# Expert phase: a small Pool instruction takes the place of the repeated semaphore waits ahead of the indirect gathers and scatters

A Trainium2 kernel in raw Bass, reviewed for correctness before it was run.

## The reference

~~~python
import math
import jax, jax.numpy as jnp
from jax import lax
import numpy as np
D_MODEL = 1024
BATCH = 1
SEQ = 2048
DEPTH = 1
DEC_BATCH = 1
DEC_SEQ = 256
PAST_LEN = 128
D_MIX = D_MODEL
D_HYENA = D_MIX // 2
HYENA_GROUPS = 8
HYENA_ORDER = 2
SHORT_CONV = 3
FILTER_BANDS = 16
FILTER_EMB = 1 + 2 * FILTER_BANDS
FILTER_HIDDEN = 64
N_DIR = 2
DECAY_MIN = -math.log(1e-2) / 1.5
DECAY_MAX = -math.log(1e-2) / 0.3
DECAY_SHIFT = 0.05
N_HEADS = 8
QK_NOPE = 64
QK_ROPE = 32
QK_HEAD = QK_NOPE + QK_ROPE
V_HEAD = 64
D_ATTN = N_HEADS * V_HEAD
Q_LORA = 256
KV_LORA = 128
ROPE_THETA = 10000.0
Q_BLOCK = 128
N_EXPERTS = 16
EC_CAPACITY = 2
D_EXPERT = 512
EPS = 1e-6
COL_HYENA = (HYENA_ORDER + 1) * D_HYENA
COL_Q = COL_HYENA + Q_LORA
COL_KV = COL_Q + KV_LORA
D_IN = COL_KV + QK_ROPE
kernel_name = "hymba_hyena_mla_ec_encoder"
def rms_norm(x, g):
    xf = x.astype(jnp.float32)
    y = xf * lax.rsqrt(jnp.mean(xf * xf, axis=-1, keepdims=True) + EPS)
    return (y * g.astype(jnp.float32)).astype(x.dtype)
def short_conv(u, w, b):
    L = u.shape[1]
    up = jnp.pad(u, ((0, 0), (1, 1), (0, 0)))
    return up[:, :L] * w[0] + up[:, 1:L + 1] * w[1] + up[:, 2:] * w[2] + b
def hyena_filters(L, w1, b1, w2, b2, w3, freq, decay):
    f32 = jnp.float32
    t_idx = jnp.arange(L, dtype=f32)[:, None]
    t = t_idx / (L - 1)
    bands = jnp.linspace(1e-4, FILTER_BANDS - 1, FILTER_BANDS, dtype=f32)
    ang = 2.0 * math.pi * bands * t_idx / L
    feats = jnp.concatenate([t, jnp.cos(ang), -jnp.sin(ang)], axis=-1)
    fr = freq.astype(f32)
    h = jnp.sin(fr * (feats @ w1.astype(f32) + b1.astype(f32)))
    h = jnp.sin(fr * (h @ w2.astype(f32) + b2.astype(f32)))
    h = (h @ w3.astype(f32)).reshape(L, N_DIR, HYENA_ORDER, D_HYENA)
    window = jnp.exp(-t[:, :, None, None] * decay.astype(f32)) + DECAY_SHIFT
    h = h * window
    k = jnp.concatenate([h[:, 0],
                         jnp.zeros((1, HYENA_ORDER, D_HYENA), f32),
                         h[:0:-1, 1]], axis=0)
    k = k / jnp.sum(jnp.abs(k), axis=0, keepdims=True)
    return jnp.fft.rfft(k, axis=0)
def fft_conv(z, kf, bias):
    L = z.shape[1]
    zf32 = z.astype(jnp.float32)
    zf = jnp.fft.rfft(zf32, n=2 * L, axis=1)
    y = jnp.fft.irfft(zf * kf, n=2 * L, axis=1)[:, :L]
    return y + zf32 * bias.astype(jnp.float32)
def hyena_mixer(u, conv_w, conv_b, w1, b1, w2, b2, w3, freq, decay, bias):
    L = u.shape[1]
    uc = short_conv(u, conv_w, conv_b)
    v, x1, x2 = jnp.split(uc, HYENA_ORDER + 1, axis=-1)
    kf = hyena_filters(L, w1, b1, w2, b2, w3, freq, decay)
    z = x1.astype(jnp.float32) * fft_conv(v, kf[:, 0], bias[0])
    z = x2.astype(jnp.float32) * fft_conv(z, kf[:, 1], bias[1])
    return z.astype(u.dtype)
def rope(x, cos, sin):
    x1, x2 = jnp.split(x, 2, axis=-1)
    return x * cos + jnp.concatenate([-x2, x1], axis=-1) * sin
def mla_mixer(cq, ckv, krope, q_a_norm, w_uq, kv_a_norm, w_ukv, q_norm, k_norm):
    f32 = jnp.float32
    B, L, _ = cq.shape
    q = (rms_norm(cq, q_a_norm) @ w_uq).reshape(B, L, N_HEADS, QK_HEAD)
    kv = (rms_norm(ckv, kv_a_norm) @ w_ukv).reshape(B, L, N_HEADS, QK_NOPE + V_HEAD)
    k_nope, v = kv[..., :QK_NOPE], kv[..., QK_NOPE:]
    k = jnp.concatenate([k_nope, jnp.broadcast_to(krope[:, :, None, :], (B, L, N_HEADS, QK_ROPE))], axis=-1)
    q = rms_norm(q, q_norm).astype(f32)
    k = rms_norm(k, k_norm).astype(f32)
    pos = jnp.arange(L, dtype=f32)
    inv_freq = ROPE_THETA ** (-jnp.arange(0, QK_ROPE, 2, dtype=f32) / QK_ROPE)
    ang = pos[:, None] * inv_freq
    ang = jnp.concatenate([ang, ang], axis=-1)[:, None, :]
    cos, sin = jnp.cos(ang), jnp.sin(ang)
    q = jnp.concatenate([q[..., :QK_NOPE], rope(q[..., QK_NOPE:], cos, sin)], axis=-1) * (QK_HEAD ** -0.5)
    k = jnp.concatenate([k[..., :QK_NOPE], rope(k[..., QK_NOPE:], cos, sin)], axis=-1)
    v = v.astype(f32)
    qb = q.reshape(B, L // Q_BLOCK, Q_BLOCK, N_HEADS, QK_HEAD).transpose(1, 0, 2, 3, 4)
    def attend(q_blk):
        s = jnp.einsum('bqhd,bkhd->bhqk', q_blk, k)
        p = jax.nn.softmax(s, axis=-1)
        return jnp.einsum('bhqk,bkhd->bqhd', p, v)
    o = lax.map(attend, qb)
    return o.transpose(1, 0, 2, 3, 4).reshape(B, L, D_ATTN).astype(cq.dtype)
def ec_moe(x, w_router, w_gate, w_up, w_down):
    B, L, D = x.shape
    N = B * L
    cap = max(1, EC_CAPACITY * N // N_EXPERTS)
    xt = x.reshape(N, D)
    aff = jax.nn.softmax((xt @ w_router).astype(jnp.float32), axis=-1)
    gates, idx = lax.top_k(aff.T, cap)
    xs = xt[idx]
    h = jax.nn.silu(jnp.einsum('ecd,edf->ecf', xs, w_gate)) * jnp.einsum('ecd,edf->ecf', xs, w_up)
    y = jnp.einsum('ecf,efd->ecd', h, w_down) * gates[..., None].astype(x.dtype)
    out = jnp.zeros((N, D), x.dtype).at[idx.reshape(-1)].add(y.reshape(-1, D).astype(x.dtype))
    return out.reshape(B, L, D)
def setup_inputs(seed: int = 0) -> dict:
    key = jax.random.key(seed)
    ks = jax.random.split(key, 32)
    f32 = jnp.float32
    def nrm(k, shape, scale):
        return jax.random.normal(k, shape, f32) * scale
    def gain(k, shape):
        return 1.0 + 0.05 * jax.random.normal(k, shape, f32)
    return {
        "x_prompt": nrm(ks[0], (BATCH, SEQ, D_MODEL), 1.0),
        "x_sample": nrm(ks[1], (DEC_BATCH, DEC_SEQ, D_MODEL), 1.0),
        "attn_norm": gain(ks[2], (DEPTH, D_MODEL)),
        "w_in": nrm(ks[3], (DEPTH, D_MODEL, D_IN), D_MODEL ** -0.5),
        "conv_w": nrm(ks[4], (DEPTH, SHORT_CONV, COL_HYENA), SHORT_CONV ** -0.5),
        "conv_b": nrm(ks[5], (DEPTH, COL_HYENA), 0.02),
        "filt_w1": nrm(ks[6], (DEPTH, FILTER_EMB, FILTER_HIDDEN), FILTER_EMB ** -0.5),
        "filt_b1": nrm(ks[7], (DEPTH, FILTER_HIDDEN), 0.02),
        "filt_w2": nrm(ks[8], (DEPTH, FILTER_HIDDEN, FILTER_HIDDEN), FILTER_HIDDEN ** -0.5),
        "filt_b2": nrm(ks[9], (DEPTH, FILTER_HIDDEN), 0.02),
        "filt_w3": nrm(ks[10], (DEPTH, FILTER_HIDDEN, N_DIR * HYENA_ORDER * D_HYENA), FILTER_HIDDEN ** -0.5),
        "filt_freq": gain(ks[11], (DEPTH, FILTER_HIDDEN)),
        "filt_decay": jax.random.uniform(ks[12], (DEPTH, N_DIR, HYENA_ORDER, D_HYENA), f32, DECAY_MIN, DECAY_MAX),
        "hyena_bias": nrm(ks[13], (DEPTH, HYENA_ORDER, D_HYENA), 1.0),
        "q_a_norm": gain(ks[14], (DEPTH, Q_LORA)),
        "w_uq": nrm(ks[15], (DEPTH, Q_LORA, N_HEADS * QK_HEAD), Q_LORA ** -0.5),
        "kv_a_norm": gain(ks[16], (DEPTH, KV_LORA)),
        "w_ukv": nrm(ks[17], (DEPTH, KV_LORA, N_HEADS * (QK_NOPE + V_HEAD)), KV_LORA ** -0.5),
        "q_norm": gain(ks[18], (DEPTH, QK_HEAD)),
        "k_norm": gain(ks[19], (DEPTH, QK_HEAD)),
        "out_norm": gain(ks[20], (DEPTH, D_MIX)),
        "w_out": nrm(ks[21], (DEPTH, D_MIX, D_MODEL), D_MIX ** -0.5),
        "mlp_norm": gain(ks[22], (DEPTH, D_MODEL)),
        "w_router": nrm(ks[23], (DEPTH, D_MODEL, N_EXPERTS), D_MODEL ** -0.5),
        "w_gate": nrm(ks[24], (DEPTH, N_EXPERTS, D_MODEL, D_EXPERT), D_MODEL ** -0.5),
        "w_up": nrm(ks[25], (DEPTH, N_EXPERTS, D_MODEL, D_EXPERT), D_MODEL ** -0.5),
        "w_down": nrm(ks[26], (DEPTH, N_EXPERTS, D_EXPERT, D_MODEL), D_EXPERT ** -0.5),
    }
def reference(x_prompt, x_sample, attn_norm, w_in, conv_w, conv_b, filt_w1, filt_b1, filt_w2, filt_b2,
              filt_w3, filt_freq, filt_decay, hyena_bias, q_a_norm, w_uq, kv_a_norm, w_ukv, q_norm, k_norm,
              out_norm, w_out, mlp_norm, w_router, w_gate, w_up, w_down):
    def trunk(x):
        B, L, _ = x.shape
        for l in range(DEPTH):
            u = rms_norm(x, attn_norm[l]) @ w_in[l]
            y_h = hyena_mixer(u[..., :COL_HYENA], conv_w[l], conv_b[l], filt_w1[l], filt_b1[l],
                              filt_w2[l], filt_b2[l], filt_w3[l], filt_freq[l], filt_decay[l], hyena_bias[l])
            y_a = mla_mixer(u[..., COL_HYENA:COL_Q], u[..., COL_Q:COL_KV], u[..., COL_KV:],
                            q_a_norm[l], w_uq[l], kv_a_norm[l], w_ukv[l], q_norm[l], k_norm[l])
            y = jnp.concatenate([y_h, y_a], axis=-1).reshape(B, L, 2, D_MIX // 2)
            y = rms_norm(y, out_norm[l].reshape(2, D_MIX // 2)).reshape(B, L, D_MIX)
            x = x + y @ w_out[l]
            x = x + ec_moe(rms_norm(x, mlp_norm[l]), w_router[l], w_gate[l], w_up[l], w_down[l])
        return x
    y_prompt = trunk(x_prompt)
    y_sample = trunk(x_sample)
    return (y_prompt, y_sample)
_drawn_inputs = setup_inputs
def setup_inputs(seed=0):
    import zlib
    import numpy as np
    out = dict(_drawn_inputs(seed))
    spreads = {}
    factors = {'filt_b1': 8.0, 'filt_b2': 8.0, 'filt_freq': 8.0, 'filt_decay': 28.685, 'mlp_norm': 2.821}
    for name, (base, spread) in spreads.items():
        noise = np.random.default_rng([zlib.crc32(name.encode()), seed]).standard_normal(out[name].shape)
        drawn = base * np.exp(spread * noise) if base else spread * noise
        out[name] = __import__('jax').numpy.asarray(drawn.astype(out[name].dtype))
    for name, factor in factors.items():
        out[name] = (out[name] * factor).astype(out[name].dtype)
    return out
~~~

## The kernel before

This version passed the check below.

Parts that the change does not touch are left out, as marked.

~~~python
import math
from contextlib import ExitStack
import numpy as np
import concourse.bass as bass
from concourse import mybir
F32, BF16, I32, U32 = mybir.dt.float32, mybir.dt.bfloat16, mybir.dt.int32, mybir.dt.uint32
ALU = mybir.AluOpType
ACT = mybir.ActivationFunctionType
AX = mybir.AxisListType
P = 128
D = 1024
KD = D // P
GROUPS = (2048, 256)
T = sum(GROUPS)
NT = T // P
NTP = GROUPS[0] // P
DH = 512
CH = 3 * DH
QL, KVL, RD = 256, 128, 32
CM = QL + KVL + RD
NH, ND, QH, VH = 8, 64, 96, 64
E_N, FE = 16, 512
FEAT, FH = 33, 64
N2 = 64
EPS = 1e-6
U_OFF = (1, GROUPS[0] + 3)
U_ROWS = T + 4
CAPS = tuple(2 * n // E_N for n in GROUPS)
def dft_tables(L):
    N = 2 * L
    N1, T1 = N // N2, L // N2
    J = P // T1
# ... lines 33 to 70 left out
def token_order(L):
    T1 = L // N2
    J = P // T1
# ... lines 74 to 107 left out
def semaphores(nc, ctx, prefix):
# ... lines 109 to 111 left out
    def sem(name):
        taken.append(nc.alloc_semaphore(prefix + name))
        return taken[-1]
    return sem
def project(nc, io):
    with ExitStack() as ctx:
        def sb(name, shape, dt=F32):
            return ctx.enter_context(nc.sbuf_tensor(name, shape, dt))
# ... lines 120 to 134 left out
        pT = ctx.enter_context(nc.psum_tensor("pj_pT", [P, KD, P], F32))
        pU = [ctx.enter_context(nc.psum_tensor(f"pj_pU{c}", [P, 512], F32)) for c in range(4)]
# ... lines 137 to 179 left out
        def _(pool):
# ... lines 181 to 187 left out
            def root(t, b):
                pool.wait_ge(squared, t + 1)
                if not early(t):
                    pool.wait_ge(normed, t - 1)
                pool.tensor_tensor(mse[:, b:b + 1], ms[:, b:b + 1], eps[:, 0:1], ALU.add).then_inc(with_eps, 1)
                pool.wait_ge(with_eps, t + 1)
                pool.tensor_tensor(rstd[:, b:b + 1], mse[:, b:b + 1], mhalf[:, 0:1], ALU.pow).then_inc(have_rstd, 1)
# ... lines 195 to 275 left out
def latent(nc, io):
    H2 = 2 * NH
    with ExitStack() as ctx:
        def sb(name, shape, dt=F32):
            return ctx.enter_context(nc.sbuf_tensor(name, shape, dt))
# ... lines 281 to 306 left out
        pT = ctx.enter_context(nc.psum_tensor("lt_pT", [P, 512], F32))
        pQ = ctx.enter_context(nc.psum_tensor("lt_pQ", [P, 1024], F32))
        pK = ctx.enter_context(nc.psum_tensor("lt_pK", [P, NH, ND + VH], F32))
        pH = [ctx.enter_context(nc.psum_tensor(f"lt_pH{b}", [P, 4, P], F32)) for b in range(2)]
# ... lines 311 to 319 left out
        WTS = 16 * 8
# ... lines 321 to 349 left out
        def _(pool):
# ... lines 351 to 353 left out
            def front(t, b):
                pool.wait_ge(squared, 2 * t + 2)
                if not early(t):
                    pool.wait_ge(c_normed, 2 * t - 2)
                pool.tensor_tensor(mse[:, b, :], ms[:, b, :], eps[:, 0:2], ALU.add).then_inc(with_eps, 1)
                pool.wait_ge(with_eps, t + 1)
                pool.tensor_tensor(rc[:, b, :], mse[:, b, :], mhalf[:, 0:2], ALU.pow).then_inc(have_rc, 1)
            def back(t, b):
                pool.wait_ge(summed, t + 1)
                pool.tensor_tensor(sse[:, :], ss[:, :], eps[:, :], ALU.add).then_inc(with_eps2, 1)
                pool.wait_ge(with_eps2, t + 1)
                if not (isinstance(t, int) and t == 0):
# ... lines 366 to 452 left out
        def _(dve):
# ... lines 454 to 467 left out
            def back(t, b):
# ... lines 469 to 472 left out
                if not (isinstance(t, int) and t == 0):
                    dve.wait_ge(with_eps2, t)
                dve.tensor_reduce(ss[:, :], sq[:, :, :], AX.X, ALU.add).then_inc(summed, 1)
                dve.wait_ge(have_rh, t + 1)
                dve.tensor_tensor(x, x, rh[:, :].unsqueeze(2).to_broadcast([P, H2, QH]), ALU.mult).then_inc(chain, 1)
# ... lines 478 to 487 left out
                dve.wait_ge(chain, 6 * t + 6)
                dve.tensor_tensor(turn, ra[:, :, :], rb[:, :, :], ALU.add).then_inc(roped, 1)
            pipelined(dve, front, back)
def attend(nc, io):
    for g in range(2):
        attend_group(nc, io, g)
def attend_group(nc, io, g):
    L = GROUPS[g]
    g0 = sum(GROUPS[:g])
    QB = min(512, L)
    NQ, KT, QT = L // QB, L // P, L // P
    NS = NQ * KT
    MC = min(1024, L)
    MS = L // MC
    SLOTS = QT * MS
    TQ = QB // P
# ... lines 504 to 506 left out
    VW = P
    with ExitStack() as ctx:
        def sb(name, shape, dt=F32):
            return ctx.enter_context(nc.sbuf_tensor(f"at{g}_{name}", shape, dt))
        def ps(name, shape):
            return ctx.enter_context(nc.psum_tensor(f"at{g}_{name}", shape, F32))
# ... lines 513 to 695 left out
TWO_PI = (6.28125, 0.0019340515136718750, 2 * math.pi - 6.28125 - 0.0019340515136718750)
ROUND = 1.5 * 2.0 ** 23
PI_BELOW = 3.1415925
# ... lines 699 to 701 left out
def hyena_group(nc, io, g):
    L = GROUPS[g]
    T1 = L // N2
    J = P // T1
    NI = N2 // J
    N1 = 2 * T1
    with ExitStack() as ctx:
        def sb(name, shape, dt=F32):
            return ctx.enter_context(nc.sbuf_tensor(f"hy{g}_{name}", shape, dt))
# ... lines 711 to 732 left out
def filter_features(nc, io, s):
    g, L = s["g"], s["L"]
    C = min(512, L)
    with ExitStack() as ctx:
        def sb(name, shape):
            return ctx.enter_context(nc.sbuf_tensor(f"ff{g}_{name}", shape, F32))
# ... lines 739 to 744 left out
        pA = ctx.enter_context(nc.psum_tensor(f"ff{g}_pA", [FH, L], F32))
        loaded, made, chain, sines, masked = sem("loaded"), sem("made"), sem("chain"), sem("sines"), sem("masked")
        layers = ((w1, feats, b1, h1), (w2, h1, b2, s["h2T"]))
        STEPS = 7
# ... lines 749 to 766 left out
        def _(dve):
            dve.memset(s["ones"][:, :], 1.0)
            for n, (_, _, b, out) in enumerate(layers):
                dve.wait_ge(made, n + 1)
                if n:
                    dve.wait_ge(sines, n)
                dve.tensor_scalar(arg[:, :], pA[:, :], b[:, 0:1], fr[:, 0:1], ALU.add, ALU.mult).then_inc(chain, 1)
                dve.wait_ge(chain, STEPS * n + 1)
                dve.tensor_scalar(turns[:, :], arg[:, :], 1 / (2 * math.pi), ROUND, ALU.mult, ALU.add).then_inc(chain, 1)
                dve.wait_ge(chain, STEPS * n + 2)
                dve.tensor_scalar(turns[:, :], turns[:, :], ROUND, None, ALU.subtract).then_inc(chain, 1)
                for m, part in enumerate(TWO_PI):
                    dve.wait_ge(chain, STEPS * n + 3 + m)
                    dve.scalar_tensor_tensor(arg[:, :], turns[:, :], -part, arg[:, :], ALU.mult, ALU.add).then_inc(chain, 1)
                dve.wait_ge(chain, STEPS * n + 6)
                dve.tensor_scalar(arg[:, :], arg[:, :], PI_BELOW, -PI_BELOW, ALU.min, ALU.max).then_inc(chain, 1)
# ... lines 783 to 790 left out
def short_convolution(nc, io, s):
    g, L, NI, J = s["g"], s["L"], s["NI"], s["J"]
    with ExitStack() as ctx:
        def sb(name, shape):
            return ctx.enter_context(nc.sbuf_tensor(f"sc{g}_{name}", shape, F32))
        sem = semaphores(nc, ctx, f"sc{g}_")
        PARTS = s["PARTS"]
# ... lines 798 to 836 left out
        def _(dve):
            dve.wait_ge(wts, 64)
            def step(i, b, more):
# ... lines 840 to 842 left out
                dve.wait_ge(scaled, 2 * i + 2)
                dve.tensor_tensor(u[:, b, 1, :], u[:, b, 1, :], taps[:, 3, :], ALU.add).then_inc(summed, 1)
                dve.wait_ge(summed, 4 * i + 1)
                dve.tensor_tensor(u[:, b, 1, :], u[:, b, 1, :], u[:, b, 2, :], ALU.add).then_inc(summed, 1)
                dve.wait_ge(summed, 4 * i + 2)
                dve.wait_ge(scaled_pool, i + 1)
                dve.tensor_tensor(u[:, b, 1, :], u[:, b, 1, :], u[:, b, 0, :], ALU.add).then_inc(summed, 1)
                dve.wait_ge(summed, 4 * i + 3)
                dve.tensor_copy(z[:, i, :, :] if isinstance(i, int) else s["z"][:, :, :].rearrange(
# ... lines 852 to 854 left out
def filter_first_stage(nc, io, s, order):
    g, L, NI, N1 = s["g"], s["L"], s["NI"], s["N1"]
    with ExitStack() as ctx:
        def sb(name, shape):
            return ctx.enter_context(nc.sbuf_tensor(f"fs{g}{order}_{name}", shape, F32))
# ... lines 860 to 869 left out
        pH = [ctx.enter_context(nc.psum_tensor(f"fs{g}{order}_pH{d}", [P, DH], F32)) for d in range(2)]
        pA = [ctx.enter_context(nc.psum_tensor(f"fs{g}{order}_pA{m}", [P, DH], F32)) for m in range(4)]
# ... lines 872 to 899 left out
        def _(pool):
            def step(i, b):
                pool.wait_ge(tapped, 2 * i + 2)
                if not early(i):
                    pool.wait_ge(a_made, 4 * i - 4)
                pool.tensor_tensor(sd[:, b, 0, :], tap[:, b, 0, :], tap[:, b, 1, :], ALU.add).then_inc(mixed, 1)
                pool.tensor_tensor(sd[:, b, 1, :], tap[:, b, 0, :], tap[:, b, 1, :], ALU.subtract).then_inc(mixed, 1)
            pairs(pool, step)
# ... lines 908 to 958 left out
        def _(dve):
            dve.memset(s["acc"][:, :], 0.0).then_inc(zeroed, 1)
            dve.wait_ge(zeroed, 1)
            def step(i, b):
# ... lines 963 to 965 left out
                for d in range(2):
                    dve.wait_ge(windows, 2 * i + d + 1)
                    dve.wait_ge(h_made, 2 * i + d + 1)
                    dve.scalar_tensor_tensor(tap[:, b, d, :], win[:, b, d, :], 0.05, pH[d][:, :], ALU.add, ALU.mult
                                             ).then_inc(tapped, 1)
            def lag(i, b):
                dve.wait_ge(sized, i + 1)
                dve.wait_ge(summed, i)
                dve.tensor_tensor(s["acc"][:, :, :], s["acc"][:, :, :], size[:, b, :, :], ALU.add).then_inc(summed, 1)
            pairs(dve, step, lag)
            dve.wait_ge(total, 1)
            dve.reciprocal(s["rn"][:, :], pA[0][:, :]).then_inc(total, 1)
            dve.wait_ge(total, 2)
def signal_first_stage(nc, io, s, order):
    g, NI = s["g"], s["NI"]
    with ExitStack() as ctx:
        sem = semaphores(nc, ctx, f"sf{g}{order}_")
        a = ctx.enter_context(nc.sbuf_tensor(f"sf{g}{order}_a", [P, 2, 2, DH], F32))
        pA = [ctx.enter_context(nc.psum_tensor(f"sf{g}{order}_pA{m}", [P, DH], F32)) for m in range(4)]
# ... lines 985 to 1010 left out
def spectrum_products(nc, io, s, order):
    g, N1 = s["g"], s["N1"]
    NB = N1 // 2
    with ExitStack() as ctx:
        def sb(name, shape):
            return ctx.enter_context(nc.sbuf_tensor(f"sp{g}{order}_{name}", shape, F32))
        def ps(name):
            return ctx.enter_context(nc.psum_tensor(f"sp{g}{order}_{name}", [P, DH], F32))
# ... lines 1019 to 1117 left out
def last_stage(nc, io, s, order):
    g, L, NI, J = s["g"], s["L"], s["NI"], s["J"]
    g0 = sum(GROUPS[:g])
    with ExitStack() as ctx:
        def sb(name, shape):
            return ctx.enter_context(nc.sbuf_tensor(f"ls{g}{order}_{name}", shape, F32))
# ... lines 1124 to 1129 left out
        pY = [ctx.enter_context(nc.psum_tensor(f"ls{g}{order}_pY{b}", [P, DH], F32)) for b in range(2)]
# ... lines 1131 to 1185 left out
        def _(dve):
            def step(i, b):
# ... lines 1188 to 1190 left out
                dve.wait_ge(biased, i + 1)
                dve.tensor_tensor(ynorm[:, b, :], ynorm[:, b, :], zb[:, b, :], ALU.add).then_inc(chain, 1)
                dve.wait_ge(chain, 3 * i + 2)
                if order == 1 and not early(i):
# ... lines 1195 to 1198 left out
def merge(nc, io):
    with ExitStack() as ctx:
        def sb(name, shape, dt=F32):
            return ctx.enter_context(nc.sbuf_tensor("mg_" + name, shape, dt))
        def ps(name, shape):
            return ctx.enter_context(nc.psum_tensor("mg_" + name, shape, F32))
# ... lines 1205 to 1233 left out
        WTS = 16 * (KD + 4)
# ... lines 1235 to 1259 left out
        def _(pool):
# ... lines 1261 to 1263 left out
            def of_y(t, b):
                pool.wait_ge(squared, 2 * t + 2)
                if not early(t):
                    pool.wait_ge(y_normed, 2 * t - 2)
                pool.tensor_tensor(mye[:, b, :], my[:, b, :], eps[:, :], ALU.add).then_inc(eps_y, 1)
                pool.wait_ge(eps_y, t + 1)
                pool.tensor_tensor(ry[:, b, :], mye[:, b, :], mhalf[:, :], ALU.pow).then_inc(root_y, 1)
            def step(t, b):
# ... lines 1272 to 1274 left out
                if not early(t):
                    pool.wait_ge(x_normed, t - 1)
                pool.tensor_tensor(mxe[:, b:b + 1], mx[:, b:b + 1], eps[:, 0:1], ALU.add).then_inc(eps_x, 1)
                pool.wait_ge(eps_x, t + 1)
                pool.tensor_tensor(rx[:, b:b + 1], mxe[:, b:b + 1], mhalf[:, 0:1], ALU.pow).then_inc(root_x, 1)
# ... lines 1280 to 1369 left out
                        last = pe.matmul(pU[:, h * 512:(h + 1) * 512], yT[b][:, k, :], w[:, k, h * 512:(h + 1) * 512],
                                         start=(k == 0), stop=(k == KD - 1))
                last.then_inc(produced, 1)
                if not (isinstance(t, int) and t == 0):
                    turn_x(t - 1, 1 - b)
                if not (isinstance(t, int) and t == NT - 1):
                    turn_y(t + 1, 1 - b)
                if not (isinstance(t, int) and t == 0):
                    route(t - 1, 1 - b)
            turn_y(0, 0)
            over_tiles(pe, step)
            turn_x(NT - 1, 1)
            route(NT - 1, 1)
        @block.vector
        def _(dve):
            def norm_y(t, b):
                dve.wait_ge(root_y, t + 1)
                if not early(t):
                    dve.wait_ge(y_turned, t - 1)
                for h in range(2):
                    dve.tensor_scalar(yn[:, b, h * DH:(h + 1) * DH], y[:, b, h * DH:(h + 1) * DH], ry[:, b, h:h + 1],
                                      None, ALU.mult).then_inc(y_normed, 1)
            def step(t, b):
                if not (isinstance(t, int) and t == NT - 1):
                    norm_y(t + 1, 1 - b)
                dve.wait_ge(produced, t + 1)
                dve.wait_ge(x2_out[b], 8 * t - 8 * b)
                for h in range(2):
                    dve.tensor_tensor(x2[:, b, h * 512:(h + 1) * 512], x[:, b, h * 512:(h + 1) * 512],
                                      pU[:, h * 512:(h + 1) * 512], ALU.add).then_inc(added, 1)
                dve.wait_ge(root_x, t + 1)
                if not early(t):
                    dve.wait_ge(x_turned, t - 1)
                    dve.wait_ge(xn_out[b], 8 * t - 8 * b)
                dve.scalar_tensor_tensor(xn[:, b, :], x2[:, b, :], rx[:, b:b + 1], mgain[:, :], ALU.mult, ALU.mult
                                         ).then_inc(x_normed, 1)
            norm_y(0, 0)
            dve.wait_ge(wts, WTS)
            for k in range(KD):
                dve.tensor_scalar(w[:, k, :], w[:, k, :], ogain[:, k:k + 1], None, ALU.mult).then_inc(scaled, 1)
            over_tiles(dve, step)
SLOT_TILES = ((0, 0, P), (0, P, P), (1, 0, CAPS[1]))
NTOK = sum(n for _, _, n in SLOT_TILES)
def moe(nc, io):
    with ExitStack() as ctx:
        def sb(name, dt=F32):
            return ctx.enter_context(nc.sbuf_tensor("mo_" + name, [P, len(SLOT_TILES), E_N], dt))
        chosen = {"gather": sb("gather", I32), "scatter": sb("scatter", I32), "gate": sb("gate")}
        choose(nc, io, chosen)
        experts(nc, io, chosen)
def choose(nc, io, chosen):
    assert CAPS[0] == 2 * P
    with ExitStack() as ctx:
        def sb(name, shape, dt=F32):
            return ctx.enter_context(nc.sbuf_tensor("ch_" + name, shape, dt))
        def ps(name, shape):
            return ctx.enter_context(nc.psum_tensor("ch_" + name, shape, F32))
        sem = semaphores(nc, ctx, "ch_")
        eye = sb("eye", [P, P])
        lg = sb("lg", [E_N, T])
        ex = sb("ex", [P, NT, E_N])
        top, tot, inv = sb("top", [P, NT]), sb("tot", [P, NT]), sb("inv", [P, NT])
        aff = sb("aff", [E_N, T])
        val = sb("val", [E_N, NTOK])
        idx = sb("idx", [E_N, NTOK], U32)
        idf = sb("idf", [E_N, NTOK])
        pT = ps("pT", [P, NT, E_N])
        pA = ps("pA", [E_N, 5 * 512])
        pC = ps("pC", [P, 2, len(SLOT_TILES), E_N])
        loaded, turned, chain, exps, back = sem("loaded"), sem("turned"), sem("chain"), sem("exps"), sem("back")
        aff_ready, picked, columns, placed = sem("aff_ready"), sem("picked"), sem("columns"), sem("placed")
        inverted, eights = sem("summed"), sem("eights")
        block = ctx.enter_context(nc.Block())
        @block.sync
        def _(sp):
            sp.dma_start(eye[:, :], io["tab_eye"]).then_inc(loaded, 16)
            sp.dma_start(lg[:, :], io["LG"]).then_inc(loaded, 16)
        @block.tensor
        def _(pe):
            pe.wait_ge(loaded, 32)
            for t in range(NT):
                last = pe.transpose(pT[:, t, :], lg[:, t * P:(t + 1) * P], eye[0:E_N, 0:E_N])
            last.then_inc(turned, 1)
            pe.wait_ge(chain, 4)
            for t in range(NT):
                last = pe.transpose(pA[:, t * P:(t + 1) * P], ex[:, t, :], eye[:, :])
            last.then_inc(back, 1)
            pe.wait_ge(picked, 2)
            s0 = 0
            for c, (g, a, n) in enumerate(SLOT_TILES):
                for m, src in enumerate((idf, val)):
                    last = pe.transpose(pC[0:n, m, c, :], src[:, s0:s0 + n], eye[0:E_N, 0:E_N])
                s0 += n
            last.then_inc(columns, 1)
        @block.scalar
        def _(act):
            act.wait_ge(chain, 2)
            act.activation(ex[:, :, :], ex[:, :, :], ACT.Exp).then_inc(exps, 1)
            act.wait_ge(back, 1)
            act.activation(aff[:, GROUPS[0]:], pA[:, GROUPS[0]:T], ACT.Copy).then_inc(aff_ready, 1)
            act.activation(aff[:, 0:GROUPS[0]], pA[:, 0:GROUPS[0]], ACT.Copy).then_inc(aff_ready, 1)
        @block.vector
        def _(dve):
            def step(ins, sem, n):
                ins.then_inc(sem, 1)
                dve.wait_ge(sem, n)
            dve.wait_ge(turned, 1)
            step(dve.tensor_reduce(top[:, :], pT[:, :, :], AX.X, ALU.max), chain, 1)
            step(dve.tensor_tensor(ex[:, :, :], pT[:, :, :], top[:, :].unsqueeze(2).to_broadcast([P, NT, E_N]),
                                   ALU.subtract), chain, 2)
            dve.wait_ge(exps, 1)
            dve.tensor_reduce(tot[:, :], ex[:, :, :], AX.X, ALU.add).then_inc(inverted, 1)
            dve.wait_ge(inverted, 1)
            step(dve.reciprocal(inv[:, :], tot[:, :]), chain, 3)
            step(dve.tensor_tensor(ex[:, :, :], ex[:, :, :], inv[:, :].unsqueeze(2).to_broadcast([P, NT, E_N]),
                                   ALU.mult), chain, 4)
            dve.memset(chosen["gather"][:, :, :], 0).then_inc(placed, 1)
            dve.memset(chosen["scatter"][:, :, :], 0).then_inc(placed, 1)
            count = 0
            for g, order in ((1, 1), (0, 2)):
                dve.wait_ge(aff_ready, order)
                rest = aff[:, sum(GROUPS[:g]):sum(GROUPS[:g + 1])]
                s0 = sum(CAPS[:g])
                for r in range(CAPS[g] // 8):
                    v8, i8 = val[:, s0 + 8 * r:s0 + 8 * r + 8], idx[:, s0 + 8 * r:s0 + 8 * r + 8]
                    step(dve.max(v8, rest), eights, count + 1)
                    step(dve.max_index(i8, v8, rest), eights, count + 2)
                    step(dve.match_replace(rest, v8, rest, -1.0), eights, count + 3)
                    count += 3
            step(dve.tensor_copy(idf[:, :], idx[:, :]), picked, 1)
            dve.tensor_copy(val[:, 0:1], val[:, 0:1]).then_inc(picked, 1)
            dve.wait_ge(columns, 1)
            dve.wait_ge(placed, 2)
            for c, (g, a, n) in enumerate(SLOT_TILES):
                dve.tensor_copy(chosen["scatter"][0:n, c, :], pC[0:n, 0, c, :]).then_inc(placed, 1)
                dve.tensor_scalar(chosen["gather"][0:n, c, :], pC[0:n, 0, c, :], float(sum(GROUPS[:g])), None, ALU.add
                                  ).then_inc(placed, 1)
                dve.tensor_copy(chosen["gate"][0:n, c, :], pC[0:n, 1, c, :]).then_inc(placed, 1)
            dve.wait_ge(placed, 2 + 3 * len(SLOT_TILES))
def experts(nc, io, chosen):
    NC = len(SLOT_TILES)
    FT = FE // P
    starts = [sum(n for _, _, n in SLOT_TILES[:c]) for c in range(NC)]
    with ExitStack() as ctx:
        def sb(name, shape, dt=F32):
            return ctx.enter_context(nc.sbuf_tensor("ex_" + name, shape, dt))
        def ps(name, shape):
            return ctx.enter_context(nc.psum_tensor("ex_" + name, shape, F32))
        sem = semaphores(nc, ctx, "ex_")
        eye = sb("eye", [P, P])
        wg = [sb(f"wg{b}", [P, KD, FE]) for b in range(2)]
        wu = [sb(f"wu{b}", [P, KD, FE]) for b in range(2)]
        wd = [sb(f"wd{b}", [P, FT, D]) for b in range(2)]
        now_g = [sb(f"now_g{b}", [P, NC], I32) for b in range(2)]
        now_s = [sb(f"now_s{b}", [P, NC], I32) for b in range(2)]
        now_w = [sb(f"now_w{b}", [P, NC]) for b in range(2)]
        xs = [[sb(f"xs{b}{c}", [P, D]) for c in range(NC)] for b in range(2)]
        xT = sb("xT", [P, KD, NTOK])
        si = sb("si", [P, 2, NTOK])
        hT = sb("hT", [P, FT, NTOK])
        ys = [[sb(f"ys{b}{c}", [P, D]) for c in range(NC)] for b in range(2)]
        pT = ps("pT", [P, 2, 512])
        pG = [ps(f"pG{r}", [P, 512]) for r in range(2)]
        pU = [ps(f"pU{r}", [P, 512]) for r in range(2)]
        pY = ps("pY", [P, D])
        wts = sem("wts")
        gu_in = [sem(f"gu_in{b}") for b in range(2)]
        d_in = [sem(f"d_in{b}") for b in range(2)]
        placed = sem("placed")
        gathered = [sem(f"gathered{b}") for b in range(2)]
        x_turned, xT_ready, gate_made, up_made = sem("x_turned"), sem("xT_ready"), sem("gate_made"), sem("up_made")
        silued, h_ready, y_made, y_ready = sem("silued"), sem("h_ready"), sem("y_made"), sem("y_ready")
        scattered = sem("scattered")
        block = ctx.enter_context(nc.Block())
        def over_experts(eng, step):
            step(0, 0, True)
            step(1, 1, True)
            with eng.Fori(1, E_N // 2 - 1) as i:
                step(2 * i, 0, True)
                step(2 * i + 1, 1, True)
            step(E_N - 2, 0, True)
            step(E_N - 1, 1, False)
        def load_gu(eng, e, b):
            for w, name in ((wg, "w_gate"), (wu, "w_up")):
                eng.dma_start(w[b][:, :, :], io[name][0, e, :, :].rearrange("(k p) f -> p k f", p=P)).then_inc(gu_in[b], 16)
        def load_d(eng, e, b):
            eng.dma_start(wd[b][:, :, :], io["w_down"][0, e, :, :].rearrange("(k p) f -> p k f", p=P)).then_inc(d_in[b], 16)
        @block.sync
        def _(sp):
            sp.dma_start(eye[:, :], io["tab_eye"]).then_inc(wts, 16)
            for b in range(2):
                load_gu(sp, b, b)
                load_d(sp, b, b)
            def step(e, b):
                sp.wait_ge(up_made, FT * e + FT)
                load_gu(sp, e + 2, b)
                sp.wait_ge(y_made, NC * e + NC)
                load_d(sp, e + 2, b)
            with sp.Fori(0, E_N // 2 - 1) as i:
                step(2 * i, 0)
                step(2 * i + 1, 1)
        @block.gpsimd
        def _(pool):
            def gather(e, b):
                pool.wait_ge(placed, 3 * e + 3)
                if not early(e):
                    pool.wait_ge(x_turned, 4 * e - 4)
                pool.wait_ge(placed, 3)
                for c, (g, _, n) in enumerate(SLOT_TILES):
                    pool.indirect_dma_start(out=xs[b][c][0:n, :], out_offset=None, in_=io["XN"],
                                            in_offset=bass.IndirectOffsetOnAxis(ap=now_g[b][0:n, c:c + 1], axis=0)
                                            ).then_inc(gathered[b], 16)
            def step(e, b, more):
                if more:
                    gather(e + 1, 1 - b)
                if not (isinstance(e, int) and e == 0):
                    pool.wait_ge(scattered, 16 * NC * e)
                for c, (g, _, n) in enumerate(SLOT_TILES):
                    pool.wait_ge(y_ready, NC * e + c + 1)
                    pool.wait_ge(y_ready, 1)
                    out = io[("y_prompt", "y_sample")[g]][0]
                    pool.indirect_dma_start(out=out, out_offset=bass.IndirectOffsetOnAxis(ap=now_s[b][0:n, c:c + 1], axis=0),
                                            in_=ys[b][c][0:n, :], in_offset=None, compute_op=ALU.add).then_inc(scattered, 16)
            gather(0, 0)
            over_experts(pool, step)
            pool.wait_ge(scattered, 16 * NC * E_N)
        @block.scalar
        def _(act):
            def copies(e, b):
                for j in range(KD // 2):
                    act.wait_ge(x_turned, 4 * e + j + 1)
                    if j == 0 and not (isinstance(e, int) and e == 0):
                        act.wait_ge(up_made, FT * e)
                    act.activation(xT[:, 2 * j:2 * j + 2, :], pT[:, :, 0:NTOK], ACT.Copy).then_inc(xT_ready, 1)
            def step(e, b, more):
                for f in range(FT):
                    act.wait_ge(gate_made, FT * e + f + 1)
                    if not (isinstance(e, int) and e == 0 and f < 2):
                        act.wait_ge(h_ready, FT * e + f - 1)
                    act.activation(si[:, f % 2, :], pG[f % 2][:, 0:NTOK], ACT.Silu).then_inc(silued, 1)
                if more:
                    copies(e + 1, 1 - b)
            copies(0, 0)
            over_experts(act, step)
        @block.tensor
        def _(pe):
            def turn(e, b):
                pe.wait_ge(gathered[b], 24 * e - 24 * b + 48)
                for j in range(KD // 2):
                    if not (isinstance(e, int) and e == 0 and j == 0):
                        pe.wait_ge(xT_ready, 4 * e + j)
                    for m in range(2):
                        for c, (_, _, n) in enumerate(SLOT_TILES):
                            k = 2 * j + m
                            last = pe.transpose(pT[:, m, starts[c]:starts[c] + n], xs[b][c][0:n, k * P:(k + 1) * P],
                                                eye[0:n, 0:n])
                    last.then_inc(x_turned, 1)
            def step(e, b, more):
                pe.wait_ge(gu_in[b], 16 * e - 16 * b + 32)
                pe.wait_ge(xT_ready, 4 * e + 4)
                for f in range(FT):
                    for out, w, done, free in ((pG, wg, gate_made, silued), (pU, wu, up_made, h_ready)):
                        if not (isinstance(e, int) and e == 0 and f < 2):
                            pe.wait_ge(free, FT * e + f - 1)
                        for k in range(KD):
                            last = pe.matmul(out[f % 2][:, 0:NTOK], w[b][:, k, f * P:(f + 1) * P], xT[:, k, :],
                                             start=(k == 0), stop=(k == KD - 1))
                        last.then_inc(done, 1)
                if more:
                    turn(e + 1, 1 - b)
                pe.wait_ge(d_in[b], 8 * e - 8 * b + 16)
                pe.wait_ge(h_ready, FT * e + FT)
                for c, (_, _, n) in enumerate(SLOT_TILES):
                    if not (isinstance(e, int) and e == 0 and c == 0):
                        pe.wait_ge(y_ready, NC * e + c)
                    for h in range(2):
                        for f in range(FT):
                            last = pe.matmul(pY[0:n, h * 512:(h + 1) * 512], hT[:, f, starts[c]:starts[c] + n],
                                             wd[b][:, f, h * 512:(h + 1) * 512], start=(f == 0), stop=(f == FT - 1))
                    last.then_inc(y_made, 1)
            pe.wait_ge(wts, 16)
            turn(0, 0)
            over_experts(pe, step)
        @block.vector
        def _(dve):
            def place(e, b):
                if not early(e):
                    dve.wait_ge(scattered, 16 * NC * (e - 1))
                for dst, name in ((now_g, "gather"), (now_s, "scatter"), (now_w, "gate")):
                    for_c = dst[b][:, :]
                    if name == "gate":
                        dve.tensor_copy(dst[b][:, 0:2], chosen[name][:, 0:2, bass.ds(e, 1)].rearrange("p c e -> p (c e)"))
                        dve.tensor_copy(dst[b][0:CAPS[1], 2:3], chosen[name][0:CAPS[1], 2, bass.ds(e, 1)]).then_inc(placed, 1)
                    else:
                        dve.tensor_copy(for_c, chosen[name][:, :, bass.ds(e, 1)].rearrange("p c e -> p (c e)")).then_inc(placed, 1)
            def step(e, b, more):
                if more:
                    place(e + 1, 1 - b)
                for f in range(FT):
                    dve.wait_ge(silued, FT * e + f + 1)
                    dve.wait_ge(up_made, FT * e + f + 1)
                    if f == 0 and not (isinstance(e, int) and e == 0):
                        dve.wait_ge(y_made, NC * e)
                    dve.tensor_tensor(hT[:, f, :], si[:, f % 2, :], pU[f % 2][:, 0:NTOK], ALU.mult).then_inc(h_ready, 1)
                if not early(e):
                    dve.wait_ge(scattered, 16 * NC * (e - 1))
                for c, (_, _, n) in enumerate(SLOT_TILES):
                    dve.wait_ge(y_made, NC * e + c + 1)
                    if c == 0:
                        dve.wait_ge(placed, 3 * e + 3)
                    dve.tensor_scalar(ys[b][c][0:n, :], pY[0:n, :], now_w[b][0:n, c:c + 1], None, ALU.mult
                                      ).then_inc(y_ready, 1)
            place(0, 0)
            over_experts(dve, step)
INPUTS = {
    "x_prompt": (1, GROUPS[0], D), "x_sample": (1, GROUPS[1], D), "attn_norm": (1, D), "w_in": (1, D, CH + CM),
    "conv_w": (1, 3, CH), "conv_b": (1, CH), "filt_w1": (1, FEAT, FH), "filt_b1": (1, FH), "filt_w2": (1, FH, FH),
    "filt_b2": (1, FH), "filt_w3": (1, FH, 4 * DH), "filt_freq": (1, FH), "filt_decay": (1, 2, 2, DH),
    "hyena_bias": (1, 2, DH), "q_a_norm": (1, QL), "w_uq": (1, QL, NH * QH), "kv_a_norm": (1, KVL),
    "w_ukv": (1, KVL, NH * (ND + VH)), "q_norm": (1, QH), "k_norm": (1, QH), "out_norm": (1, D), "w_out": (1, D, D),
    "mlp_norm": (1, D), "w_router": (1, D, E_N), "w_gate": (1, E_N, D, FE), "w_up": (1, E_N, D, FE),
    "w_down": (1, E_N, FE, D),
}
COLUMNS = {"attn_norm": P, "q_a_norm": P, "kv_a_norm": P, "out_norm": P, "filt_b1": FH, "filt_b2": FH, "filt_freq": FH}
def lay_out(name, a):
    a = np.ascontiguousarray(a)
    return np.ascontiguousarray(a.reshape(-1, COLUMNS[name]).T) if name in COLUMNS else a
def laid_shape(name):
    n = INPUTS[name][-1]
    return (COLUMNS[name], n // COLUMNS[name]) if name in COLUMNS else INPUTS[name]
SCRATCH = {
    "U": (U_ROWS, CH),
    "C": (T, CM),
    "QK": (2 * NH, QH, T),
    "V": (T, NH, VH),
    "YA": (T, DH), "YH": (T, DH),
    "A": (2 * GROUPS[0], DH),
    "B": (2 * GROUPS[0], DH),
    "Z": (2 * GROUPS[0], DH),
    "G": (2 * GROUPS[0], DH),
    "XN": (T, D),
    "LG": (E_N, T),
}
PHASES = ["project", "latent", "attend", "hyena", "merge", "moe"]
def build(nc, io, phases=PHASES):
    makers = {"project": project, "latent": latent, "attend": attend, "hyena": hyena,
              "merge": merge, "moe": moe}
    for name in phases:
        makers[name](nc, io)
def kernel(**inputs):
    import concourse.bacc as bacc
    from concourse.bass_utils import run_bass_kernel_spmd
    nc = bacc.Bacc("TRN2", target_bir_lowering=False, num_devices=1)
    arrays = {"in_" + name: lay_out(name, inputs[name]) for name in INPUTS}
    io = {name: nc.dram_tensor("in_" + name, laid_shape(name), F32, kind="ExternalInput").ap() for name in INPUTS}
    for name, a in tables().items():
        arrays[name] = a
        io[name] = nc.dram_tensor(name, a.shape, F32, kind="ExternalInput").ap()
    for name, shape in SCRATCH.items():
        io[name] = nc.dram_tensor("s_" + name, shape, F32, kind="Internal").ap()
    for name, L in (("y_prompt", GROUPS[0]), ("y_sample", GROUPS[1])):
        io[name] = nc.dram_tensor(name, (1, L, D), F32, kind="ExternalOutput").ap()
    build(nc, io)
    r = run_bass_kernel_spmd(nc, [arrays], core_ids=[0])
    return r.results[0]["y_prompt"], r.results[0]["y_sample"]
~~~

## The change

Each indirect DMA group on the Pool queue was preceded by its real wait and then by a second, weaker wait on the same semaphore. The change drops the second wait and puts a tiny Pool add, `tick()`, between the real wait and the DMA, so that a genuine engine instruction absorbs the wait before descriptors are generated. The add works on a private two-column tile, `mark`, that is zeroed once. It reads column 0 and writes column 1, so no tick depends on another's result.

~~~diff
--- before.py
+++ after.py
@@ -1531,9 +1531,10 @@
         pT = ps("pT", [P, 2, 512])
         pG = [ps(f"pG{r}", [P, 512]) for r in range(2)]
         pU = [ps(f"pU{r}", [P, 512]) for r in range(2)]
         pY = ps("pY", [P, D])
-        wts = sem("wts")
+        mark = sb("mark", [P, 2])
+        wts, ticks = sem("wts"), sem("ticks")
         gu_in = [sem(f"gu_in{b}") for b in range(2)]
         d_in = [sem(f"d_in{b}") for b in range(2)]
         placed = sem("placed")
         gathered = [sem(f"gathered{b}") for b in range(2)]
@@ -1569,13 +1570,17 @@
                 step(2 * i, 0)
                 step(2 * i + 1, 1)
         @block.gpsimd
         def _(pool):
+            pool.memset(mark[:, :], 0.0).then_inc(ticks, 1)
+            pool.wait_ge(ticks, 1)
+            def tick():
+                pool.tensor_tensor(mark[:, 1:2], mark[:, 0:1], mark[:, 0:1], ALU.add)
             def gather(e, b):
                 pool.wait_ge(placed, 3 * e + 3)
                 if not early(e):
                     pool.wait_ge(x_turned, 4 * e - 4)
-                pool.wait_ge(placed, 3)
+                tick()
                 for c, (g, _, n) in enumerate(SLOT_TILES):
                     pool.indirect_dma_start(out=xs[b][c][0:n, :], out_offset=None, in_=io["XN"],
                                             in_offset=bass.IndirectOffsetOnAxis(ap=now_g[b][0:n, c:c + 1], axis=0)
                                             ).then_inc(gathered[b], 16)
@@ -1585,9 +1590,9 @@
                 if not (isinstance(e, int) and e == 0):
                     pool.wait_ge(scattered, 16 * NC * e)
                 for c, (g, _, n) in enumerate(SLOT_TILES):
                     pool.wait_ge(y_ready, NC * e + c + 1)
-                    pool.wait_ge(y_ready, 1)
+                    tick()
                     out = io[("y_prompt", "y_sample")[g]][0]
                     pool.indirect_dma_start(out=out, out_offset=bass.IndirectOffsetOnAxis(ap=now_s[b][0:n, c:c + 1], axis=0),
                                             in_=ys[b][c][0:n, :], in_offset=None, compute_op=ALU.add).then_inc(scattered, 16)
             gather(0, 0)
~~~

## The check

The check is the build for the chip, then a run in the instruction-level simulator with its race detector on. The run must end, and the outputs must be finite and agree with the reference within bounds. The ways it can end:

A. it passes
B. a data race: two accesses to the same memory (SBUF, PSUM or DRAM) that nothing orders, a PSUM bank conflict among them
C. a semaphore race: a wait that different increments can meet, or an increment or clear that is not ordered with a wait and can change what the wait sees
D. deadlock or hang: instructions wait on each other for ever, whether the build finds the cycle, the simulator stops, or the run times out
E. NaN or inf turns up in an output or on the way
F. wrong values: finite, but they differ from the reference by more than the check allows
G. a read of memory that was never written or still holds another tile's data, or an access out of bounds
H. the build refuses the kernel: no space, an operand or instruction that the hardware rules do not allow, or a check of the builder such as low-precision accumulation
I. the chip stops the program with an error

## The review, before the run

**Removed waits.** `pool.wait_ge(placed, 3)` followed `pool.wait_ge(placed, 3 * e + 3)`, which is at least as strong for every e. `pool.wait_ge(y_ready, 1)` followed `NC * e + c + 1`, which is at least 1. No ordering value is lost, so the index tiles `now_g` and `now_s` and the rows `ys` stay covered, provided the remaining wait still holds back the DMA behind the tick. The Pool stream is in order, so it should.

**Semaphore counts.** `ticks` gets one increment from the memset and has one wait for 1. `gathered`, `scattered`, `placed` and `y_ready` keep their counts: 48 per gather, 48 per scatter, 3 placements and 3 results per expert. No new cycle appears, because `tick()` neither waits nor signals.

**Space and legality.** `mark` adds 8 bytes per partition to roughly 160 KB, which fits. PSUM is still eight banks: `pT` 2, `pG` 2, `pU` 2, `pY` 2. A `[P, 1]` Pool `tensor_tensor` with `ALU.add` is already used for `mse`.

**Initialisation and numerics.** The memset writes both columns, and `pool.wait_ge(ticks, 1)` orders it before the first tick's read of column 0 and write of column 1. Zero plus zero is finite, and nothing consumes column 1.

**Tick against tick.** This is the doubtful place. `pool.tensor_tensor(mark[:, 1:2], mark[:, 0:1], mark[:, 0:1], ALU.add)` has no `then_inc`, and every tick writes the same column. There are 16 gather ticks and 48 scatter ticks, so 64 writes to the same 4 bytes per partition.

Between the tick of `gather(0, 0)` and that of `gather(1, 1)`, Pool issues three DMAs and then waits for `placed >= 6`. That value comes from DVE's `place(0, 0)` and `place(1, 1)`. Both experts are presumably early, so neither placement depends on Pool, and no semaphore path says the first tick has completed. The three scatter ticks of one expert are separated only by `y_ready` waits, which advance on PE and DVE work. The two-column layout removes read-after-write and write-after-read but leaves write-after-write.

Does Pool program order excuse that? On silicon, each core serves its own 16 partitions in order. The Trainium skill's GPSIMD Engine Reference says completion does not hold back the next Pool instruction, and that it gates whatever waits on the instruction's semaphore. A detector that trusts semaphores alone would report two unordered writes to `mark[:, 1:2]`.

The passing code treats same-engine overwrites this way. In `choose`, the DVE memsets of `chosen` carry `then_inc(placed, 1)`. DVE then executes `dve.wait_ge(placed, 2)` before its own copies overwrite them, with no reader in between. That wait is aimed only at a same-engine write-after-write.

The counter-evidence is the PE matmul chain, which rewrites one PSUM region without waits. PE completes in order and accumulation is its normal use, so an exemption there need not extend to Pool.

**End of block.** The final tick has no completion wait. No later phase reuses that memory.

The place that deserves least trust is the `tick()` body: a repeated write to one address with no completion semaphore. An increment on `ticks`, waited on before the next tick, would close it.

Chances: A 0.28, B 0.60, C 0.02, D 0.02, E 0.01, F 0.02, G 0.01, H 0.03, I 0.01.

Forecast: B.

## The result

The version failed with a data race.

~~~text
RaceCondition: Single-core race (core 0)
WRITE(ex_mark) without proper synchronization with prior op WRITE(ex_mark) which is Pool instruction #352, but this WRITE is only synchronized with Pool instructions through #351.
Prior Instruction I-12067 :  PL TensorTensor wait:S[ex_placed]>=3 out=[dt.float32@ex_mark_set+1:[[2, 128], [1, 1]]] in=[dt.float32@ex_mark_set:[[2, 128], [1, 1]], dt.float32@ex_mark_set:[[2, 128], [1, 1]]] op=AluOpType.add 
Current Instruction I-12078 :  PL TensorTensor wait:S[ex_placed]>=6 out=[dt.float32@ex_mark_set+1:[[2, 128], [1, 1]]] in=[dt.float32@ex_mark_set:[[2, 128], [1, 1]], dt.float32@ex_mark_set:[[2, 128], [1, 1]]] op=AluOpType.add 
~~~

## The repair

A later version passed the same check. Against the failing version:

~~~diff
--- before.py
+++ after.py
@@ -1567,37 +1567,38 @@
                 sp.wait_ge(y_made, NC * e + NC)
                 load_d(sp, e + 2, b)
             with sp.Fori(0, E_N // 2 - 1) as i:
                 step(2 * i, 0)
                 step(2 * i + 1, 1)
         @block.gpsimd
         def _(pool):
             pool.memset(mark[:, :], 0.0).then_inc(ticks, 1)
             pool.wait_ge(ticks, 1)
-            def tick():
-                pool.tensor_tensor(mark[:, 1:2], mark[:, 0:1], mark[:, 0:1], ALU.add)
+            def tick(n):
+                pool.wait_ge(ticks, n + 1)
+                pool.tensor_tensor(mark[:, 1:2], mark[:, 0:1], mark[:, 0:1], ALU.add).then_inc(ticks, 1)
             def gather(e, b):
                 pool.wait_ge(placed, 3 * e + 3)
                 if not early(e):
                     pool.wait_ge(x_turned, 4 * e - 4)
-                tick()
+                tick((NC + 1) * e - NC if not isinstance(e, int) or e else 0)
                 for c, (g, _, n) in enumerate(SLOT_TILES):
                     pool.indirect_dma_start(out=xs[b][c][0:n, :], out_offset=None, in_=io["XN"],
                                             in_offset=bass.IndirectOffsetOnAxis(ap=now_g[b][0:n, c:c + 1], axis=0)
                                             ).then_inc(gathered[b], 16)
             def step(e, b, more):
                 if more:
                     gather(e + 1, 1 - b)
                 if not (isinstance(e, int) and e == 0):
                     pool.wait_ge(scattered, 16 * NC * e)
                 for c, (g, _, n) in enumerate(SLOT_TILES):
                     pool.wait_ge(y_ready, NC * e + c + 1)
-                    tick()
+                    tick((NC + 1) * e + 1 + more + c)
                     out = io[("y_prompt", "y_sample")[g]][0]
                     pool.indirect_dma_start(out=out, out_offset=bass.IndirectOffsetOnAxis(ap=now_s[b][0:n, c:c + 1], axis=0),
                                             in_=ys[b][c][0:n, :], in_offset=None, compute_op=ALU.add).then_inc(scattered, 16)
             gather(0, 0)
             over_experts(pool, step)
             pool.wait_ge(scattered, 16 * NC * E_N)
         @block.scalar
         def _(act):
             def copies(e, b):
~~~

## Why

The fault is the body of `tick()`: `pool.tensor_tensor(mark[:, 1:2], mark[:, 0:1], mark[:, 0:1], ALU.add)`. It has no `then_inc`, so no increment of its own tells a wait that it has finished. Every call writes the same column of `mark`.

The order of events is short:
1. The memset signals `ticks`, and Pool waits for 1.
2. `gather(0, 0)` waits for `placed` at 3 * 0 + 3 = 3, runs the first tick and issues three indirect DMAs.
3. `over_experts` calls `step(0, 0, True)`, which first calls `gather(1, 1)`. That waits for `placed` at 3 * 1 + 3 = 6 and runs the second tick.

These are the two instructions in the message. The prior one carries `wait:S[ex_placed]>=3`, the current one `wait:S[ex_placed]>=6`, and both have `out=` at `ex_mark_set+1`.

`placed` is raised by DVE copies. It tells Pool nothing about Pool's own first add.

The message calls the first tick Pool instruction #352 and says that the second is synchronized only through #351. That fits the memset being the last Pool instruction whose completion a wait had observed. The numbering of the memset is inferred; the tool does not print it.

The wording "through" also suggests that a wait on a later signalled compute instruction of an engine covers the earlier compute instructions of that engine. The passing code agrees: in `place`, the first `gate` copy has no `then_inc`, but the copy after it has one, on the same engine. Between the two ticks Pool issues DMAs and waits for `placed`. Nothing there waits for an increment of the first tick or of a later Pool compute instruction, so nothing there orders the second tick after the first.

The reads play no part. Column 0 is written once, before the wait on `ticks`, and column 1 is never read.

In the repair, two lines inside `tick(n)` work together. `.then_inc(ticks, 1)` publishes each add's completion, and `pool.wait_ge(ticks, n + 1)` holds the next add until the memset and the n adds before it are done.

The index arithmetic at the call sites is needed too, since n must be the running number of the tick. With NC = 3:
- The first gather passes 0.
- `gather(1, 1)` passes 4 - 3 = 1.
- The scatters of expert 0 pass 2, 3, 4.
- `gather(2, 0)` passes 5.
- The scatters of expert 1 pass 6, 7, 8.
- The scatters of expert 14 pass 58, 59, 60.
- The last expert has `more` False, so its scatters pass 61, 62, 63.

That is 64 ticks, numbered without a gap. The special case for e = 0 is needed because the formula would give -3.

This is a real ordering, so the repair cures what the tool names, though no value changes by it. Nothing in the repair restores `pool.wait_ge(placed, 3)` or `pool.wait_ge(y_ready, 1)`. Their removal is therefore not the fault, as the passing repair shows.

The run stopped at the first pair. Whether the scatter ticks would have been reported as well was not run. Dropping the ticks and keeping only the stronger waits was also not run.

## On a chip

No harm to the result is to be expected from the reported pair of writes. By the code, every tick writes 0.0 + 0.0 and nothing reads column 1, so any order leaves the same bytes. The Trainium skill's "GPSIMD Engine Reference" adds that each core works on its own 16 partitions and starts the next instruction after finishing its share of the last; no chip run is shown.

## The review in hindsight

The review was right, in the letter and in the pair of instructions. The deciding step was to notice that the add "has no `then_inc`, and every tick writes the same column", and then to ask whether `placed >= 6` says anything about the first tick. It saw that `placed` comes from DVE alone, so no path leads back to Pool's own write.

The support from passing code was well chosen. In `choose`, the memsets of `chosen` signal `placed`, and DVE waits for 2 before overwriting them, with no reader in between. That showed that the kernel there orders two writes of one engine to the same place.

One point could have been carried further. In `place`, the first `gate` copy is unsignalled and yet passed, with a signalled DVE copy right after it. Comparing that with the tick, which has no signalled Pool compute instruction after it, would have separated the two cases and could have lowered the 0.28 left on A.

## What to carry to other kernels

When a change adds a small helper instruction with a scratch output, treat the scratch as a real buffer: repeated writes to it by the same engine, PE apart, need an order that the race detector can follow. Check that the helper, or a later compute instruction of its engine, signals completion and that the next use waits for it, or that an explicit drain stands between; a wait on another engine's semaphore does not do this by itself. If the helper is called from several places, number its calls through first trips, loop trips and the last trip, so that each wait counts all earlier increments.
